# A change to a kernel

A Trainium2 kernel in raw Bass. Each change is traced through the code before it is run; then its result is given, and at the end why.

## The inputs

From the reference program:

~~~python
D_MODEL = 1024
BATCH = 1
SEQ = 512
DEPTH = 2
GRID_W = 64
CTX_LEN = 256
D_MIX = D_MODEL
F_GROUPS = 4
F_GROUP_DIM = 64
F_WIDTH = F_GROUPS * F_GROUP_DIM
MLA_HEADS = 8
QK_NOPE_DIM = 64
QK_ROPE_DIM = 32
V_HEAD_DIM = 64
MLA_WIDTH = MLA_HEADS * V_HEAD_DIM
Q_LORA_RANK = 256
KV_LORA_RANK = 128
CONV_WIDTH = D_MIX - F_WIDTH - MLA_WIDTH
CONV_KERNEL = 31
D_IN = F_WIDTH + Q_LORA_RANK + KV_LORA_RANK + QK_ROPE_DIM + 2 * CONV_WIDTH
SPLITS = (F_WIDTH,
          F_WIDTH + Q_LORA_RANK,
          F_WIDTH + Q_LORA_RANK + KV_LORA_RANK,
          F_WIDTH + Q_LORA_RANK + KV_LORA_RANK + QK_ROPE_DIM)
D_FF = 4 * D_MODEL
N_MOD = 6
ROPE_BASE = 10000.0
ROPE_AXIS_DIM = QK_ROPE_DIM // 2
ATTN_SCALE = (QK_NOPE_DIM + QK_ROPE_DIM) ** -0.5
Q_BLOCK = 128
EPS = 1e-6
HEAD_DIM = 64
ROPE_THETA = 10000.0
DIFF_HEADS = 4
DIFF_QK_DIM = HEAD_DIM
DIFF_V_DIM = 2 * HEAD_DIM
GQA_Q_HEADS = 8
GQA_KV_HEADS = 2
GQA_GROUP = GQA_Q_HEADS // GQA_KV_HEADS
SGU_DIM = D_MODEL
CONV_W = 3
def setup_inputs(seed=0):
    out = dict(first_inputs(seed))
    for name, value in second_inputs(seed + 1).items():
        if name != "x":
            out[name + "_2"] = value
    return out
def setup_inputs(seed=0):
    import zlib
    import numpy as np
    out = dict(_drawn_inputs(seed))
    spreads = {}
    factors = {'ctx': 4.949,
     'norm1_g': 4.986,
     'q_norm_g': 8.0,
     'kv_norm_g': 8.0,
     'b_dw': 8.0,
     'conv_ln_g': 6.729,
     'conv_ln_b': 8.0,
     'diff_lq1_2': 2.945,
     'diff_lk1_2': 2.75,
     'diff_lq2_2': 3.609,
     'diff_lk2_2': 3.099,
     'diff_subln_2': 4.478,
     'gqa_q_norm_2': 8.0,
     'gqa_k_norm_2': 8.0,
     'sgu_b_s_2': 2.717,
     'ffn_conv_b_2': 7.018,
     'sgu_v_norm_2': 3.3}
    for name, (base, spread) in spreads.items():
        noise = np.random.default_rng([zlib.crc32(name.encode()), seed]).standard_normal(out[name].shape)
        drawn = base * np.exp(spread * noise) if base else spread * noise
        out[name] = __import__('jax').numpy.asarray(drawn.astype(out[name].dtype))
    for name, factor in factors.items():
        out[name] = (out[name] * factor).astype(out[name].dtype)
    return out
~~~

## The kernel

This version passes the check below. Parts that the changes do not touch are left out, as marked.

~~~python
from contextlib import ExitStack
import numpy as np
import concourse.bass as bass
from concourse import mybir
F32 = mybir.dt.float32
F32R = mybir.dt.float32r
ACT = mybir.ActivationFunctionType
ALU = mybir.AluOpType
AX = mybir.AxisListType
P = 128
D = 1024
KD = D // P
NC_, NX = 256, 512
T = NC_ + NX
CTX, LAT, ALL = (0, NC_), (NC_, T), (0, T)
# ... lines 16 to 18 left out
TAPS = 31
PAD = TAPS // 2
# ... lines 21 to 26 left out
QUARTERS, QK = 4, 8
# ... lines 28 to 33 left out
VEC_SIZES = [("bias", 4 * CH), ("norm1", 16), ("norm2", 16), ("fin1", 8), ("qn", 4), ("kvn", 2),
             ("dw", 4 * TAPS), ("bdw", 4), ("lng", 4), ("lnb", 4), ("mixn", 16), ("ffnn", 16),
# ... lines 36 to 41 left out
NVEC = _at
# ... lines 43 to 54 left out
MOD_TILES = 4 * CH
RAW = 4
# ... lines 57 to 60 left out
MOD_GROUP = 2 * KD
MOD_RING = 2
# ... lines 63 to 66 left out
def two_towers(nc, a):
    ctx = ExitStack()
    with ctx:
# ... lines 70 to 72 left out
        def at(name, cols, dt=F32, offset=None):
# ... lines 74 to 77 left out
        res, _ = at("residual", KD * T)
# ... lines 79 to 81 left out
        hid_lo_f, _ = at("hidden_lo", QK * T, F32R)
        raw, _ = at("w_raw", RAW * 1024)
        whi, _ = at("w_hi", 2 * 1024, F32R)
        wlo, _ = at("w_lo", 2 * 1024, F32R)
        mod_w, _ = at("mod_w", MOD_RING * 1024)
        small_w, _ = at("small_w", 4096)
        vec, _ = at("vectors", NVEC)
        mod, _ = at("modulation", 2 * MOD_TILES)
        cvec, _ = at("conditions", 2 * D)
        dots, _ = at("modulation_dots", 2 * MOD_GROUP)
        coef, _ = at("coefficients", 64)
        ident, _ = at("identity", P)
        ones, _ = at("ones", P)
        halves, _ = at("half_ones", P)
        swap, _ = at("pair_swap", P)
        chan_dft, _ = at("channel_dft", 256)
        rstd, _ = at("rstd", T)
        tmp, _ = at("scratch", 2 * T)
        rope, _ = at("rope", 2 * NX)
        rtmp, o_rtmp = at("rope_scratch", NX)
        tiny, _ = at("tiny", 64)
        rtmp_b = at("product_scratch", 2 * NX, mybir.dt.bfloat16, o_rtmp)[0][:, :]
        cbuf, _ = at("mixer_space", 2 * QK * T, F32, o_c)
        h_f, _ = at("in_hi_space", KD * T, F32, o_hi)
        l_f, _ = at("in_lo_space", KD * T, F32, o_lo)
        res3 = res[:, :].rearrange("p (k t) -> p k t", k=KD)
        hi3 = hi_f[:, :].rearrange("p (k t) -> p k t", k=KD)
        lo3 = lo_f[:, :].rearrange("p (k t) -> p k t", k=KD)
# ... lines 110 to 120 left out
        wf = small_w[:, 3072:3584].rearrange("p (m k c) -> p m k c", m=2, k=2)
        wp = small_w[:, 3584:4096].rearrange("p (m k c) -> p m k c", m=2, k=2)
        def region(first, k, width):
            return cbuf[:, first:first + k * width].rearrange("p (k t) -> p k t", k=k)
        cq = region(0, 2, T)
        ckv = region(1536, 1, T)
        u_pad = region(2304, 2, UW)
        conv = region(3930, 2, CW)
        sgate = region(3930, 2, T)
        v1 = region(5496, 6, 512)
        qbuf = region(8568, 2, T)
        kbuf = region(10104, 2, T)
        zf = qbuf
        tap_scratch = cbuf[:, 11640:12288]
        dft_x = h_f[:, 1536:1536 + 4096].rearrange("p (s k n) -> p s k n", s=2, k=4)
        dft_c = l_f[:, 4608:4608 + 1024].rearrange("p (s k n) -> p s k n", s=2, k=2)
        ab = l_f[:, 1536:1536 + 3072].rearrange("p (k n) -> p k n", k=6)
        pt1 = [h_f[:, 6 * T:8 * T].rearrange("p (i q) -> p i q", i=12),
               l_f[:, 6 * T:8 * T].rearrange("p (i q) -> p i q", i=12)]
        q2 = region(0, 8, NX)
        k2 = region(4096, 5, T)
        v2 = region(4096 + 3840, 6, 640)
# ... lines 143 to 159 left out
        def bank(b, r0=0, r1=P, c0=0, c1=512):
            return psum[r0:r1, b, c0:c1]
# ... lines 162 to 165 left out
        def both(layer_segs):
            return [(CTX, 0), (LAT, 1)] if layer_segs == ALL else [(CTX, 0)] if layer_segs == CTX else [(LAT, 1)]
        def w(t):
            return t[1] - t[0]
# ... lines 170 to 187 left out
        late = {n: sem(f"{n}_loaded") for n in ("dft", "small_w", "rope2", "context2", "sgu")}
# ... lines 189 to 230 left out
        def per_layer(names):
            return [{n: sem(f"{n}_{i}") for n in names} for i in (0, 1)]
        m1 = per_layer(["ckv_in", "ckv_sum", "lora_sums", "lora_ready", "v_mm", "v_cp",
                        "ab_mm", "ab_cp", "y_mm", "y_cp", "f_mm", "f_hi", "f_lo",
                        "u_ready", "u_act", "ln", "p_mm", "p_hi", "p_lo"])
        att_names = ["scores", "maxed", "exped", "p_ready", "turned", "ev",
                     "pv", "pv_hi", "pv_lo", "proj", "proj_act", "proj_dve"]
        att = [{n: sem(f"att{i}_{n}") for n in att_names[:9 if i == 2 else None]} for i in range(3)]
        s2 = {n: sem("b2_" + n) for n in ["sq", "sum", "normed", "perm", "roped",
                                          "sub_sq", "sub_sum", "sub_ln", "sub_r", "mixed", "mix_t", "mix_hi",
                                          "mix_lo", "sv_sq", "sv_sum", "ws_r", "gated", "g_ready", "prod", "f_hi", "f_lo", "sv",
                                          "lam"]}
        def mod_first(k):
            return cbuf[:, k * 2048:(k + 1) * 2048] if k < 6 else l_f[:, (k - 6) * 2048:(k - 5) * 2048]
# ... lines 245 to 247 left out
        def mla_plan(layer):
            units, rounds = [], 0
            for h in range(HEADS):
                chunks = ([(0, NC_)] if layer == 0 else []) + [(NC_, T), (NC_ + 256, T)]
                for n, (q0, nk) in enumerate(chunks):
                    units.append(dict(h=h, q0=q0, nk=nk, first=n == 0, turn=rounds,
                                      rounds=nk // 256))
                    rounds += nk // 256
            return units
        def pair_plan():
            pairs, groups = [], []
            turns = pvs = 0
            def group(tile, q0, kind, looks):
                nonlocal turns, pvs
                gr = dict(tile=tile, q0=q0, kind=kind, pv=pvs)
                pvs += 2
                groups.append(gr)
                for j in range(2):
                    for n, (qt, kt) in enumerate(looks):
                        post = "plain" if len(looks) == 1 else ("first", "second")[n]
                        rows = [slice(64 * side, 64 * side + 64) for side in range(2)]
                        pairs.append(dict(
                            group=gr, half=j, post=post, last=j == 1 and n == len(looks) - 1,
                            turn=None if post == "first" else turns,
                            q=[q2[r, qt, q0 + j * P:q0 + (j + 1) * P] for r in rows],
                            k=[k2[r, kt, :] for r in rows]))
                        turns += post != "first"
# ... lines 275 to 280 left out
            sums = [[] for _ in range(len(pairs) + 2)]
# ... lines 282 to 292 left out
        def projections(layer):
            keys = [("k", (0, 512)), ("k", (512, T))]
            queries = [("q", LAT)] + ([("q", CTX)] if layer == 0 else [])
            early = [(h, [x]) for h in range(2) for x in keys]
            seq = early + [(h, [x]) for h in range(2) for x in queries]
            before, behind = {}, {}
            per = len(plans[layer]) // HEADS
            for h in range(2, HEADS):
                at = (h - 1) * per - 2
                if layer == 0:
                    order = [(at, behind, queries[:1]), (at + 1, behind, keys[:1]),
                             (at + 2, behind, keys[1:] + queries[1:])]
                else:
                    order = [(at, behind, queries[:1]), (at + 1, before, keys[1:]),
                             (at + 1, behind, keys[:1])]
                for d, side, group in order:
                    side[d] = len(seq)
                    seq.append((h, group))
            ready = [max(n for n, (h, _) in enumerate(seq) if h == x) + 1 for x in range(HEADS)]
            roped = [min(n for n, (h, g) in enumerate(seq) if h == x and g[0] == ("q", LAT)) + 1
                     for x in range(HEADS)]
            return seq, before, behind, ready, roped
# ... lines 315 to 321 stand in the diff
                    if 0 <= d - LN_FROM[layer] - 2 * g < 3]
        flat = psum[:, :, :].rearrange("p b c -> p (b c)")
        def p_out(m, seg):
            return bank(3 + 2 * m + (seg == CTX), c1=w(seg))
        def mla_slot(i):
            return tmp2[:, i, :] if i < 2 else small_w[:, 2560:2560 + T] if i == 2 else rstd[:, :]
        def mla_scores(half, nk):
            if nk == T:
                return flat[:, half * T:half * T + T]
            return flat[:, 1024 * half:1024 * half + nk]
        def conv_of(c, seg):
            o = 0 if seg == CTX else NC_ + PAD
# ... lines 334 to 336 left out
        def ffn_marks():
            marks, count = {}, 0
            for layer in (0, 1):
                for part, kk in enumerate(FFN_PARTS):
                    for m in range(8):
                        if (m + 1) * kk % 8:
                            count += 1
                            marks[layer, part, m] = count
# ... lines 345 to 348 left out
        def _(sp):
# ... lines 350 to 393 left out
            sp.dma_start(rope[:, 0:NX], a["rope1"]).then_inc(loaded, 16)
            sp.dma_start(small_w[:, :], a["small_w"][0]).then_inc(loaded, 16)
            m0 = MOD_GROUP
            for layer in (0, 1):
# ... lines 398 to 404 left out
                if layer:
                    sp.dma_start(res3[:, :, 0:NC_], a["context2"]).then_inc(late["context2"], 16)
                sp.dma_start(h_f[:, 1536:1536 + 4096], a["dft_x"]).then_inc(late["dft"], 16)
                sp.dma_start(l_f[:, 4608:4608 + 1024], a["dft_c"]).then_inc(late["dft"], 16)
# ... lines 409 to 413 left out
                if layer == 0:
                    sp.dma_start(small_w[:, :], a["small_w"][1]).then_inc(late["small_w"], 16)
                else:
                    sp.dma_start(rope[:, :], a["rope2"]).then_inc(late["rope2"], 16)
# ... lines 418 to 432 left out
            for part, kk in enumerate(FFN_PARTS):
# ... lines 434 to 438 left out
                for j in range(kk):
                    w_step(n + j, (n + j) % 4)
                    if part and j < MOD_DOWN:
# ... lines 442 to 444 left out
            sp.dma_start(small_w[:, 0:512], a["w_s"]).then_inc(late["sgu"], 16)
            sp.dma_start(small_w[:, 512:1024], a["b_s"]).then_inc(late["sgu"], 16)
# ... lines 447 to 451 left out
        def _(pool):
            def w_low(n, j, free):
# ... lines 454 to 456 left out
                nc.gpsimd.tensor_tensor(wlo[:, (j % 2) * 1024:(j % 2 + 1) * 1024], raw3[:, j, :],
                                        whi[:, (j % 2) * 1024:(j % 2 + 1) * 1024].bitcast(F32),
                                        ALU.subtract).then_inc(lo_ready, 1)
# ... lines 460 to 469 left out
            def tap(layer, k):
                x0 = NC_ + PAD if layer else 0
                parts = [(x0, CW)] if layer else [(0, CW // 2), (CW // 2, CW)]
                for a0, a1 in parts:
                    src = u_pad[:, 1, a0 + k:a1 + k]
                    wt = V("dw", (2 * layer + 1) * TAPS + k)
                    dst = conv[:, 1, a0:a1]
                    if k == 0:
                        pooled.mark(nc.gpsimd.tensor_scalar(dst, src, wt, V("bdw", 2 * layer + 1),
                                                            ALU.mult, ALU.add))
                        continue
                    pooled.wait()
                    prod = tap_scratch[:, 0:a1 - a0]
                    pooled.mark(nc.gpsimd.tensor_scalar(prod, src, wt, None, ALU.mult))
                    pooled.wait()
                    last = nc.gpsimd.tensor_tensor(dst, dst, prod, ALU.add)
                    if k == TAPS - 1 and a1 == CW:
                        last.then_inc(tapped, 1)
                    else:
                        pooled.mark(last)
# ... lines 490 to 492 left out
            for layer in (0, 1):
# ... lines 494 to 498 left out
                for k in range(TAPS):
                    tap(layer, k)
            w_lows(n, N_TILES)
        @block.scalar
        def _(act):
            chain = Chain(act, a_chain)
            def split(n, shift=0):
# ... lines 506 to 509 left out
                nc.scalar.activation(whi[:, (j % 2) * 1024:(j % 2 + 1) * 1024], raw3[:, j, :],
                                     ACT.Copy).then_inc(hi_ready, 1)
# ... lines 512 to 545 left out
            def shifted(cols, shifts, k0=0, k1=KD, between=None):
                segs = both(cols)
                for k in range(k0, k1):
                    act.wait_ge(scaled, 8 * hi_v[0] + k + 1)
                    for (s0, s1), b in segs:
                        last = nc.scalar.activation(hi3[:, k, s0:s1], tmp2[:, k % 2, s0:s1],
# ... lines 552 to 558 left out
            def copy_out(t, dst, cols, func=ACT.Copy):
                segs = both(cols)
                for (s0, s1), b in segs:
# ... lines 562 to 575 left out
            for layer in (0, 1):
# ... lines 577 to 609 left out
                act.wait_ge(s["lora_ready"], 1)
# ... lines 611 to 615 left out
                copy_out(t0 + 8, lambda x, y: zf[:, 0, x:y], cols)
# ... lines 617 to 619 left out
                copy_out(t0 + 9, lambda x, y: zf[:, 1, x:y], cols)
                sa = att[layer]
                units = plans[layer]
                n_units = len(units)
                seq, before, behind, _, _ = projections(layer)
                def proj_ev(n):
                    h, group = seq[n]
                    act.wait_ge(sa["proj"], n + 1)
                    for i, (kind, (x, y)) in enumerate(group):
                        c = place_of(group, i)
                        r = 96 if kind == "q" else 64
                        dst = (qbuf if kind == "q" else kbuf)[0:r, h % 2, x:y]
                        if (kind, (x, y)) == ("q", LAT):
                            if h:
                                act.wait_ge(sa["proj_dve"], h)
                            nc.scalar.activation(rtmp[96:128, :], bank(7, 96, 128), ACT.Copy,
                                                 scale=-MLA_SCALE)
                        last = nc.scalar.activation(dst, bank(7, 0, r, c, c + y - x), ACT.Copy,
                                                    scale=-MLA_SCALE if kind == "q" else 1.0)
                    last.then_inc(sa["proj_act"], 1)
                for k in range(6):
                    act.wait_ge(s["v_mm"], k + 1)
                    nc.scalar.activation(v1[:, k, :], bank(6 + k % 2), ACT.Copy).then_inc(s["v_cp"], 1)
                toks = range(0 if layer == 0 else 2, 6)
# ... lines 644 to 667 stand in the diff
                    if u >= 2:
                        act.wait_ge(sa["turned"], units[u - 2]["turn"] + units[u - 2]["rounds"])
                    for half in range(2):
                        i = 2 * u + half
                        nc.scalar.activation(mla_slot(i % 4)[:, 0:un["nk"]], mla_scores(half, un["nk"]),
                                             ACT.Exp, bias=tiny[:, 4 + i % 4:5 + i % 4], scale=-1.0,
                                             accum_out=tiny[:, 8 + i % 4:9 + i % 4])\
                          .then_inc(sa["exped"], 1)
                def ev(u):
                    for r in range(units[u]["rounds"]):
# ... lines 678 to 680 left out
                        nc.scalar.activation(pt1[u % 2][:, 4 * r:4 * r + 4, :],
                                             bank(3 + r).rearrange("p (i q) -> p i q", i=4), ACT.Copy)\
                          .then_inc(sa["ev"], 1)
                def pv_hi(u):
# ... lines 685 to 687 left out
                    for half in range(2):
                        x = un["q0"] + half * P
                        last = nc.scalar.activation(hi3[r0:r0 + 64, 2 + un["h"] // 2, x:x + P],
                                                    bank(6, 64 * half, 64 * half + 64, 0, P), ACT.Copy)
# ... lines 692 to 701 left out
                def conv_silu():
                    segs = [LAT, CTX] if layer == 0 else [LAT]
                    act.wait_ge(s["ln"], 5 * len(segs))
                    for seg in segs:
                        for c in range(2):
                            last = nc.scalar.activation(conv_of(c, seg), conv_of(c, seg), ACT.Silu,
# ... lines 708 to 714 stand in the diff
                    if d - 1 in behind:
                        proj_ev(behind[d - 1])
                    if d in before:
                        proj_ev(before[d])
                    if d == n_units:
                        conv_silu()
                    if d + 1 < n_units:
                        exps(d + 1)
# ... lines 723 to 726 left out
                for m in range(2):
                    act.wait_ge(s["p_mm"], m + 1)
                    for seg, b in both(cols):
                        last = nc.scalar.activation(hi3[:, 6 + m, seg[0]:seg[1]], p_out(m, seg), ACT.Copy)
# ... lines 731 to 743 left out
                def quarter(i, last_one=False):
                    for j in range(MLP_STEPS):
# ... lines 746 to 751 left out
                        if j < 8:
# ... lines 753 to 756 left out
                            for (s0, s1), b in both(cols):
# ... lines 758 to 761 left out
                            nc.scalar.activation(hid_hi3[:, j, c0:c1], tmp2[:, j % 2, c0:c1], ACT.Copy)\
                              .then_inc(hid_hi, 1)
                            if last_one and layer:
                                if j == 0:
                                    act.wait_ge(late["context2"], 16)
# ... lines 767 to 810 left out
            shifted(CTX, shift2, 0, 2)
            v = 6
            for j in range(QK_TILES):
# ... lines 814 to 834 left out
                if j < 3:
                    shifted(CTX, shift2, (2, 3, 6)[j], (3, 6, KD)[j])
            for c in range(V_TILES):
# ... lines 838 to 851 left out
                nc.scalar.activation(dst, src, ACT.Copy).then_inc(drained[t % 2], 1)
# ... lines 853 to 869 left out
            def pair_ev(d):
# ... lines 871 to 874 left out
                for r in range(3):
                    act.wait_ge(sa["turned"], 3 * pr["turn"] + r + 1)
                    act.wait_ge(sa["pv"], pr["group"]["pv"])
                    nc.scalar.activation(pair_pt[:, 4 * r:4 * r + 4, x:x + P],
                                         bank(4 + r).rearrange("p (i q) -> p i q", i=4), ACT.Copy)\
                      .then_inc(sa["ev"], 1)
            def pair_hi(gr, side, e):
# ... lines 882 to 888 left out
                nc.scalar.activation(dst, src, ACT.Copy).then_inc(sa["pv_hi"], 1)
            pair_exp(0)
            for d in range(n_pairs + 2):
                if d:
                    for gr, side, e, _ in pair_sums[d - 1]:
# ... lines 894 to 929 left out
            def ffn(layer, tb):
                nf = N_FFN[layer]
                pair0 = 0
                for part, kk in enumerate(FFN_PARTS):
# ... lines 934 to 937 left out
                    with act.Fori(0, kk // 2) as i:
                        for j in range(4):
# ... lines 940 to 950 left out
                            if is_up:
                                act.wait_ge(drained[(t - 1) % 2], i * 2 + ((t - 1) // 2 + 1))
                                nc.scalar.activation(gates[:, q, :], gates[:, q, :], ACT.Silu)\
                                  .then_inc(s2["f_hi"], 1)
                                act.wait_ge(s2["prod"], i * 2 + (e0 + q + 1))
                                act.wait_ge(loaded, 16 * 5)
                                nc.scalar.activation(
                                    hid_hi_f[:, bass.ds(i * 2 * NX + q * NX, NX)],
                                    prods[:, q, :], ACT.Copy).then_inc(hid_hi, 1)
# ... lines 960 to 1011 left out
            for c in range(8):
                act.wait_ge(s2["gated"], c + 1)
                nc.scalar.activation(mix_hi[:, c, :], su[:, c, :], ACT.Copy).then_inc(s2["mix_hi"], 1)
# ... lines 1015 to 1027 left out
        def _(pe):
            def tile(n, j, t, cols, rhs_hi, rhs_lo, per_k=None, first=True):
                pe.wait_ge(lo_ready, n + 1)
                if first:
                    slot_free(t)
                for k in range(8):
                    if per_k:
                        per_k(k)
                    for wt, x in ((whi3, rhs_hi), (whi3, rhs_lo), (wlo3, rhs_hi)):
                        for (s0, s1), b in both(cols):
# ... lines 1038 to 1041 left out
            def pair(n, t, cols, ready):
                for k in range(8 + PAIR_LAG):
                    for i, kk in enumerate((k, k - PAIR_LAG)):
# ... lines 1045 to 1052 left out
                        for q, (wt, x) in enumerate(((whi3, hi3), (whi3, lo3), (wlo3, hi3))):
                            for (s0, s1), b in both(cols[i]):
# ... lines 1055 to 1059 left out
            def token_major(n, toks, b0, off, ready=None):
                for h in range(2):
# ... lines 1062 to 1064 left out
                    for k in range(4):
# ... lines 1066 to 1068 left out
                        for tok in range(toks):
                            xs = slice(off + tok * P, off + (tok + 1) * P)
                            for q, (x, wt) in enumerate(((hi3, w_hi), (lo3, w_hi), (hi3, w_lo))):
# ... lines 1072 to 1089 left out
            def in_hi(k, x, y):
                return hi3[:, k, x:y]
            def in_lo(k, x, y):
                return lo3[:, k, x:y]
# ... lines 1094 to 1108 left out
            for layer in (0, 1):
# ... lines 1110 to 1132 left out
                pe.wait_ge(s["lora_ready"], 1)
                if layer:
                    pe.wait_ge(late["small_w"], 16)
# ... lines 1136 to 1142 left out
                n_units = len(units)
                seq, before, behind, heads_ready, _ = projections(layer)
                def project(n):
                    h, group = seq[n]
                    if n:
                        pe.wait_ge(sa["proj_act"], n)
                    for i, (kind, (x, y)) in enumerate(group):
                        c = place_of(group, i)
                        if kind == "q":
                            for k in range(2):
                                mm = pe.matmul(bank(7, c0=c, c1=c + y - x), uq[:, h, k, :], cq[:, k, x:y],
                                               start=(k == 0), stop=(k == 1))
                        else:
                            mm = pe.matmul(bank(7, 0, 64, c, c + y - x), uk[:, h, :], ckv[:, 0, x:y],
                                           start=True, stop=True)
                    mm.then_inc(sa["proj"], 1)
                toks = range(0 if layer == 0 else 2, 6)
                pe.wait_ge(drained[0], (t0 + 10) // 2)
                pe.wait_ge(drained[1], (t0 + 10) // 2)
                for i, k in enumerate(toks):
                    if i >= 2:
                        pe.wait_ge(s["ab_cp"], i - 1)
                    for c in range(2):
                        mm = pe.matmul(bank(i % 2, c0=256 * c, c1=256 * c + 256),
                                       zf[:, c, k * P:(k + 1) * P], chan_dft[:, :], start=True, stop=True)
# ... lines 1168 to 1205 stand in the diff
                        pe.wait_ge(sa["exped"], 2 * u)
                    if un["first"]:
                        pe.wait_ge(sa["proj_act"], heads_ready[un["h"]])
                        pe.wait_ge(sa["proj_dve"], un["h"] + 1)
                    for half in range(2):
                        q = qbuf[0:96, un["h"] % 2, un["q0"] + half * P:un["q0"] + half * P + P]
                        cuts = (0, 512 if half == 0 else 256, T) if un["nk"] == T else (0, un["nk"])
                        for n, (x, y) in enumerate(zip(cuts, cuts[1:])):
                            mm = pe.matmul(mla_scores(half, un["nk"])[:, x:y], q,
                                           kbuf[0:96, un["h"] % 2, x:y], start=True, stop=True)
                            if half == 1 and n == 0:
# ... lines 1217 to 1222 stand in the diff
                        before = [x for x in units[:u] if x["rounds"] > r]
                        if before:
                            pe.wait_ge(sa["ev"], before[-1]["turn"] + r + 1)
                        for i in range(4 * r, 4 * r + 4):
                            k, p = i // 2, mla_slot((2 * u + i % 2) % 4)
                            mm = pe.transpose(bank(3 + r, c0=i % 4 * P, c1=i % 4 * P + P),
                                              p[:, k * P:(k + 1) * P], ident[:, :])
                        mm.then_inc(sa["turned"], 1)
                def pv(u):
# ... lines 1232 to 1234 left out
                    n = un["nk"] // P
# ... lines 1236 to 1243 left out
                def pe_ln(g, seg, stage):
                    if stage == 0:
                        if g == 0:
                            pe.wait_ge(sa["proj_act"], len(seq))
# ... lines 1248 to 1253 left out
                                           start=(c == 0), stop=(c == 1))
                        mm.then_inc(s["u_ready"], 1)
                    elif stage == 1:
                        pe.wait_ge(s["ln"], 5 * g + 2)
                        for c in range(2):
# ... lines 1259 to 1269 stand in the diff
                    if d:
                        pv(d - 1)
                    if d < n_units:
                        turn(d)
                    if d in behind:
                        project(behind[d])
                    for x in ln_stages(layer, d):
                        pe_ln(*x)
                def p_sums():
                    pe.wait_ge(s["u_act"], 1)
                    for m in range(2):
                        for seg, b in both(cols):
# ... lines 1282 to 1285 left out
                def mixed_ready(k):
                    if k == 2:
                        pe.wait_ge(sa["pv_lo"], n_units * 3 // 4)
                    if k == 5:
                        pe.wait_ge(sa["pv_lo"], n_units)
# ... lines 1291 to 1301 left out
                def quarter(i, first=False):
                    if first:
                        pair(n1, t1, (cols, cols),
                             lambda k: pe.wait_ge(norm_out, 8 * (2 * layer + 1) + k + 1))
                    for j in range(2 if first else 0, MLP_STEPS):
# ... lines 1307 to 1309 left out
                        hi_, lo_ = (hi3, lo3) if j < 8 else (hid_hi3, hid_lo3)
                        for k in range(8):
                            if j == 8:
                                pe.wait_ge(hid_ready, i * 8 + (e0 + k + 1))
                            for q, (wt, x) in enumerate(((whi3, hi_), (whi3, lo_), (wlo3, hi_))):
                                for (s0, s1), b in both(cols):
# ... lines 1316 to 1319 left out
                quarter(0, first=True)
# ... lines 1321 to 1376 left out
            for tok in range(6):
                b, c0 = 4 + tok // 3, tok % 3 * P
                for k in range(8):
                    for q, (x, wt) in enumerate(((hi3, whi3), (lo3, whi3), (hi3, wlo3))):
# ... lines 1381 to 1392 left out
            def pair_scores(d):
# ... lines 1394 to 1396 left out
                for b in (0, 1):
                    for side in range(2):
                        mm = pe.matmul(bank(2 * side + b, c1=384), pr["q"][side],
                                       pr["k"][side][:, 384 * b:384 * b + 384], start=True, stop=True)
                        if b:
                            mm.then_inc(sa["scores"], 1)
# ... lines 1403 to 1551 left out
        def _(dve):
            chain = Chain(dve, d_chain)
            out_v = [0]
            def norm(v, cols, gains, shifts, between=None):
                segs = both(cols)
# ... lines 1557 to 1559 left out
                def low(k):
                    dve.wait_ge(norm_hi, 8 * o + k + 1)
                    for (s0, s1), b in segs:
                        last = nc.vector.scalar_tensor_tensor(
                            lo3[:, k, s0:s1], tmp2[:, k % 2, s0:s1], shifts(k, 1 - b),
                            hi3[:, k, s0:s1].bitcast(F32), ALU.add, ALU.subtract)
                    last.then_inc(norm_out, 1)
                for k in range(KD):
                    if k >= 2:
                        dve.wait_ge(norm_out, 8 * o + k - 1)
                    for (s0, s1), b in segs:
# ... lines 1571 to 1613 left out
            def add_residual(t, m, cols, block_, chunk):
                for (s0, s1), b in both(cols):
# ... lines 1616 to 1664 left out
            for layer in (0, 1):
# ... lines 1666 to 1696 left out
                def tap(k):
                    if k:
                        chain.wait(last_tap[0])
                    dst = conv[:, 0, x0:CW]
                    src = u_pad[:, 0, x0 + k:CW + k]
                    wt = V("dw", 2 * layer * TAPS + k)
                    if k == 0:
                        ins = nc.vector.tensor_scalar(dst, src, wt, V("bdw", 2 * layer), ALU.mult, ALU.add)
                    else:
                        ins = nc.vector.scalar_tensor_tensor(dst, src, wt, dst, ALU.mult, ALU.add)
                    if k == TAPS - 1:
                        ins.then_inc(s["u_ready"], 1)
                    else:
                        last_tap[0] = chain.mark(ins)
                def gated(k):
# ... lines 1712 to 1714 left out
                    for seg, b in both(cols):
                        o = PAD if seg == CTX else PAD + NC_ + PAD
# ... lines 1717 to 1725 left out
                nc.vector.scalar_tensor_tensor(ckv[:, 0, :], ckv[:, 0, :], V("kvn", layer), rstd[:, :],
                                               ALU.mult, ALU.mult).then_inc(s["lora_ready"], 1)
# ... lines 1728 to 1730 left out
                gated(1)
                some_mods(9, 16)
                if MOD_IN[layer]:
                    mod_out(m0, MOD_IN[layer], group, True)
                    m0 += MOD_IN[layer]
# ... lines 1736 to 1759 stand in the diff
                per = n_units // HEADS
                q_landed = projections(layer)[4]
                def rope_q(h):
                    dve.wait_ge(sa["proj_act"], q_landed[h])
                    q = qbuf[64:96, h % 2, NC_:T]
                    chain.mark(nc.vector.tensor_tensor(q, q, rope3[64:96, 0, :], ALU.mult))
                    chain.mark(nc.vector.tensor_tensor(rtmp[64:96, :], rtmp[96:128, :],
# ... lines 1767 to 1773 stand in the diff
                        dve.wait_ge(sa["scores"], i + 1)
                        nc.vector.tensor_reduce(tiny[:, 4 + i % 4:5 + i % 4],
                                                mla_scores(half, units[u]["nk"]), AX.X, ALU.min)\
                          .then_inc(sa["maxed"], 1)
                def weigh(u):
                    for i in (2 * u, 2 * u + 1):
                        dve.wait_ge(sa["exped"], i + 1)
                        r = tiny[:, 24 + i % 4:25 + i % 4]
                        chain.mark(nc.vector.reciprocal(r, tiny[:, 8 + i % 4:9 + i % 4]))
                        chain.wait()
                        p = mla_slot(i % 4)[:, 0:units[u]["nk"]]
                        nc.vector.tensor_scalar(p, p, r, None, ALU.mult).then_inc(sa["p_ready"], 1)
                def pv_lo(u):
# ... lines 1787 to 1789 left out
                    for half in range(2):
                        x = un["q0"] + half * P
                        last = nc.vector.tensor_tensor(
                            lo3[r0:r0 + 64, 2 + un["h"] // 2, x:x + P],
                            bank(6, 64 * half, 64 * half + 64, 0, P),
                            hi3[r0:r0 + 64, 2 + un["h"] // 2, x:x + P].bitcast(F32), ALU.subtract)
                    last.then_inc(sa["pv_lo"], 1)
                def dve_ln(g, seg, stage):
# ... lines 1798 to 1803 left out
                        last.then_inc(s["ln"], 1)
                    elif stage == 2:
                        dve.wait_ge(s["ln"], 5 * g + 4)
                        for c in range(2):
                            last = nc.vector.scalar_tensor_tensor(
# ... lines 1809 to 1820 stand in the diff
                    if (d + 1) % per == 0 and 2 <= (d + 1) // per + 1 < HEADS:
# ... lines 1822 to 1828 stand in the diff
                        pv_lo(d - 1)
                for m in range(2):
                    dve.wait_ge(s["p_hi"], m + 1)
                    for seg, b in both(cols):
                        last = nc.vector.tensor_tensor(lo3[:, 6 + m, seg[0]:seg[1]], p_out(m, seg),
                                                       hi3[:, 6 + m, seg[0]:seg[1]].bitcast(F32),
                                                       ALU.subtract)
# ... lines 1836 to 1859 left out
                def quarter(i, last_one=False):
                    half[1] = i * per
                    def low(j):
                        dve.wait_ge(hid_hi, i * 8 + (e0 + j + 1))
                        nc.vector.tensor_tensor(hid_lo3[:, j, c0:c1], tmp2[:, j % 2, c0:c1],
                                                hid_hi3[:, j, c0:c1].bitcast(F32), ALU.subtract)\
                          .then_inc(hid_ready, 1)
                    for j in range(MLP_STEPS):
# ... lines 1868 to 1884 left out
                        if j < 8:
                            dve.wait_ge(relued, i * 8 + (e0 + j + 1))
                            for (s0, s1), b in both(cols):
# ... lines 1888 to 1938 left out
            norm(5, CTX, border_gain, border_shift,
# ... lines 1940 to 1951 left out
            dve.wait_ge(late["rope2"], 16)
# ... lines 1953 to 1962 left out
            chain.mark(nc.vector.tensor_tensor(coef[:, 5:6], coef[:, 1:2], coef[:, 0:1], ALU.subtract))
# ... lines 1964 to 1970 left out
            def pair_max(d):
                for side in range(2):
                    i = 2 * d + side
                    dve.wait_ge(sa["scores"], i + 1)
# ... lines 1975 to 1992 left out
            def pair_lo(gr, e):
# ... lines 1994 to 1996 left out
                nc.vector.tensor_tensor(mix_lo[:, 4 + gr["tile"], x], bank(7, c1=P),
                                        mix_hi[:, 4 + gr["tile"], x].bitcast(F32), ALU.subtract)\
                  .then_inc(sa["pv_lo"], 1)
            pair_max(0)
            for d in range(n_pairs + 2):
                if d < n_pairs:
                    pair_weigh(d)
                if d:
                    for gr, side, e, _ in pair_sums[d - 1]:
# ... lines 2006 to 2037 left out
            def ffn(layer, tb, m0=None, group=None):
                nf = N_FFN[layer]
                pair0 = 0
                for part, kk in enumerate(FFN_PARTS):
# ... lines 2042 to 2044 left out
                    with dve.Fori(0, kk // 2) as i:
                        for j in range(4):
# ... lines 2047 to 2054 left out
                            side.then_inc(s2["f_lo"], 1)
                            dve.wait_ge(s2["f_lo"], i * 4 + (2 * e0 + j + 1))
# ... lines 2057 to 2060 left out
                            if is_up:
                                dve.wait_ge(s2["f_hi"], i * 2 + (e0 + q + 1))
# ... lines 2063 to 2066 left out
                                nc.vector.tensor_tensor(
                                    hid_lo_f[:, bass.ds(i * 2 * NX + q * NX, NX)], prods[:, q, :],
                                    hid_hi_f[:, bass.ds(i * 2 * NX + q * NX, NX)].bitcast(F32),
                                    ALU.subtract).then_inc(hid_ready, 1)
# ... lines 2071 to 2078 left out
                    for m in range(8):
# ... lines 2080 to 2086 left out
                        if end % 8:
                            dve.wait_ge(p_chain, marks[layer, part, m])
# ... lines 2089 to 2107 left out
            dve.wait_ge(late["sgu"], 32)
# ... lines 2109 to 2163 left out
def stream_tiles(i):
# ... lines 2165 to 2177 left out
        for part in range(QUARTERS):
# ... lines 2179 to 2192 left out
        for half in (range(4), range(4, 8)):
# ... lines 2194 to 2199 left out
    def ffn(l):
        up, down = i["ffn_w_up_2"][l], i["ffn_w_down_2"][l]
        first = 0
# ... lines 2203 to 2212 left out
        for half in (range(4), range(4, 8)):
# ... lines 2214 to 2241 left out
        half = turn(i[name][0])
# ... lines 2243 to 2248 left out
        for tap in range(3):
# ... lines 2250 to 2268 left out
def shape_tables():
# ... lines 2270 to 2275 left out
    c1, s1 = np.cos(a1), np.sin(a1)
# ... lines 2277 to 2281 left out
    half = np.eye(P).reshape(2, 2, 32, P)[:, ::-1].reshape(P, P)
    def dft(n):
# ... lines 2284 to 2322 left out
~~~

## The check

Each version is built for the chip and then run in the instruction-level simulator with its race detector on. The run must end, and the outputs must be finite and agree with the reference within bounds. A version can fail by a data race, a semaphore race, a deadlock, NaN or inf, wrong values, a read of memory that it has not written, or a refusal by the build. The simulator fills memory that was never written with NaN and refuses most reads of bytes that still belong to an earlier tile.

## Change 1, to the kernel above

~~~diff
--- before.py
+++ after.py
@@ -315,7 +315,15 @@
         def place_of(group, i):
             return sum(w(x) for _, x in group[:i])
         LN_FROM = (19, 12)
-        EARLY_TAPS = ((0, 24), (15, TAPS))
+        TAPS_BEFORE = [dict(queries=0, rope0=11, rope1=12, minimum=14, weigh=15, fourier=21),
+                       dict(queries=15, rope0=30, minimum=TAPS, weigh=TAPS, rope1=TAPS, fourier=TAPS)]
+        def fourier_out(m, seg):
+            return bank(3 + m if seg == LAT else 5 + m, c1=w(seg))
+        def early_pieces(layer, slots):
+            toks = 6 if layer == 0 else 4
+            todo = list(range(toks - 1, 8 if layer == 0 else 6))
+            each = -(-len(todo) // slots)
+            return [todo[each * i:each * i + each] for i in range(slots)]
         def ln_stages(layer, d):
             segs = [LAT, CTX] if layer == 0 else [LAT]
             return [(g, seg, d - LN_FROM[layer] - 2 * g) for g, seg in enumerate(segs)
@@ -644,24 +652,8 @@
                 for i, k in enumerate(toks):
                     act.wait_ge(s["ab_mm"], i + 1)
                     nc.scalar.activation(ab[:, k, :], bank(i % 2), ACT.Copy).then_inc(s["ab_cp"], 1)
-                    if 1 <= i <= 3:
+                    if i:
                         proj_ev(i - 1)
-                proj_ev(3)
-                for c in range(2):
-                    act.wait_ge(s["y_mm"], c + 1)
-                    for seg, b in both(cols):
-                        last = nc.scalar.activation(zf[:, c, seg[0]:seg[1]],
-                                                    bank(2 + c if b else 4 + c, c1=w(seg)), ACT.Copy)
-                    last.then_inc(s["y_cp"], 1)
-                for m in range(2):
-                    act.wait_ge(s["f_mm"], m + 1)
-                    for seg, b in both(cols):
-                        last = nc.scalar.activation(hi3[:, m, seg[0]:seg[1]],
-                                                    bank(m if b else 6 + m, c1=w(seg)), ACT.Copy)
-                    last.then_inc(s["f_hi"], 1)
-                first = min(behind.values())
-                for n in range(4, first):
-                    proj_ev(n)
                 def exps(u):
                     un = units[u]
                     act.wait_ge(sa["maxed"], 2 * u + 2)
@@ -708,7 +700,23 @@
                                                         bias=V("lnb", 2 * layer + c))
                     last.then_inc(s["u_act"], 1)
                     act.preload_act_table_set(ROOTS)
-                exps(0)
+                segs = both(cols)
+                pieces = early_pieces(layer, 2 * len(segs))
+                for c in range(2):
+                    for _ in segs:
+                        for n in pieces.pop(0):
+                            proj_ev(n)
+                    if c:
+                        exps(0)
+                    act.wait_ge(s["y_mm"], c + 1)
+                    for seg, _ in segs:
+                        last = nc.scalar.activation(zf[:, c, seg[0]:seg[1]], fourier_out(c, seg), ACT.Copy)
+                    last.then_inc(s["y_cp"], 1)
+                for m in range(2):
+                    act.wait_ge(s["f_mm"], m + 1)
+                    for seg, _ in segs:
+                        last = nc.scalar.activation(hi3[:, m, seg[0]:seg[1]], fourier_out(m, seg), ACT.Copy)
+                    last.then_inc(s["f_hi"], 1)
                 for d in range(n_units + 1):
                     if d:
                         ev(d - 1)
@@ -1168,38 +1176,13 @@
                     mm.then_inc(s["ab_mm"], 1)
                     if i == 1:
                         pe.wait_ge(s["v_cp"], 6)
-                    if 1 <= i <= 3:
+                    if i:
+                        if i == 5:
+                            pe.wait_ge(s["lora_ready"], 3)
                         project(i - 1)
-                project(3)
                 pe.wait_ge(s["v_cp"], 6)
                 pe.wait_ge(s["lora_ready"], 3)
                 pe.wait_ge(s["ab_cp"], len(toks))
-                pe.wait_ge(late["dft"], 32 * (layer + 1))
-                for c in range(2):
-                    for seg, b in both(cols):
-                        first, table = (0, dft_c) if seg == CTX else (2, dft_x)
-                        nk = w(seg) // P
-                        for k in range(nk):
-                            for part in range(2):
-                                mm = pe.matmul(bank(2 + c if b else 4 + c, c1=w(seg)),
-                                               ab[:, first + k, 256 * c + 128 * part:
-                                                  256 * c + 128 * part + 128],
-                                               table[:, part, k, :], start=(k == 0 and part == 0),
-                                               stop=(k == nk - 1 and part == 1))
-                    mm.then_inc(s["y_mm"], 1)
-                pe.wait_ge(s["y_cp"], 2)
-                pe.wait_ge(sa["proj_act"], 4)
-                for m in range(2):
-                    for seg, b in both(cols):
-                        for c in range(2):
-                            mm = pe.matmul(bank(m if b else 6 + m, c1=w(seg)), wf[:, m, c, :],
-                                           zf[:, c, seg[0]:seg[1]], start=(c == 0), stop=(c == 1))
-                    mm.then_inc(s["f_mm"], 1)
-                pe.wait_ge(s["f_lo"], 2)
-                first = min(behind.values())
-                half = 4 + (first - 4) // 2
-                for n in range(4, half):
-                    project(n)
                 def scores(u):
                     un = units[u]
                     if u:
@@ -1217,6 +1200,36 @@
                                 mm.then_inc(sa["scores"], 1 if un["nk"] == T else 2)
                     if un["nk"] == T:
                         mm.then_inc(sa["scores"], 1)
+                segs = both(cols)
+                pieces = early_pieces(layer, 2 * len(segs))
+                for c in range(2):
+                    for seg, _ in segs:
+                        for n in pieces.pop(0):
+                            project(n)
+                        if c == 0:
+                            pe.wait_ge(late["dft"], 32 * (layer + 1))
+                        first, table = (0, dft_c) if seg == CTX else (2, dft_x)
+                        nk = w(seg) // P
+                        for k in range(nk):
+                            for part in range(2):
+                                mm = pe.matmul(fourier_out(c, seg),
+                                               ab[:, first + k, 256 * c + 128 * part:
+                                                  256 * c + 128 * part + 128],
+                                               table[:, part, k, :], start=(k == 0 and part == 0),
+                                               stop=(k == nk - 1 and part == 1))
+                    mm.then_inc(s["y_mm"], 1)
+                    if c == 0:
+                        scores(0)
+                for m in range(2):
+                    for c in range(2):
+                        if m == 0:
+                            pe.wait_ge(s["y_cp"], c + 1)
+                        for seg, _ in segs:
+                            mm = pe.matmul(fourier_out(m, seg), wf[:, m, c, :],
+                                           zf[:, c, seg[0]:seg[1]], start=(c == 0), stop=(c == 1))
+                    mm.then_inc(s["f_mm"], 1)
+                scores(1)
+                pe.wait_ge(s["f_lo"], 2)
                 def turn(u):
                     pe.wait_ge(sa["p_ready"], 2 * u + 2)
                     for r in range(units[u]["rounds"]):
@@ -1259,11 +1272,8 @@
                             mm = pe.matmul(bank(7, c1=w(seg)), ones[:, :], u_pad[:, c, 0:w(seg)],
                                            start=(c == 0), stop=(c == 1))
                         mm.then_inc(s["ln"], 1)
-                scores(0)
-                for n in range(half, first):
-                    project(n)
                 for d in range(n_units + 1):
-                    if d + 1 < n_units:
+                    if d and d + 1 < n_units:
                         scores(d + 1)
                     if d in before:
                         project(before[d])
@@ -1736,24 +1746,18 @@
                     group += 1
                 for i in (0, 1):
                     dve.wait_ge(drained[i], (t0 + 6) // 2)
-                for k in range(EARLY_TAPS[layer][0]):
-                    tap(k)
+                taken = [0]
+                def taps(until):
+                    for k in range(taken[0], until):
+                        tap(k)
+                    taken[0] = until
+                taps(TAPS_BEFORE[layer]["queries"])
                 dve.wait_ge(s["lora_sums"], 2)
                 c0, c1 = cols
                 for k in range(2):
                     nc.vector.scalar_tensor_tensor(cq[:, k, c0:c1], cq[:, k, c0:c1],
                                                    V("qn", 2 * layer + k), rstd[:, c0:c1],
                                                    ALU.mult, ALU.mult).then_inc(s["lora_ready"], 1)
-                for k in range(*EARLY_TAPS[layer]):
-                    tap(k)
-                for m in range(2):
-                    dve.wait_ge(s["f_hi"], m + 1)
-                    for seg, b in both(cols):
-                        last = nc.vector.tensor_tensor(lo3[:, m, seg[0]:seg[1]],
-                                                       bank(m if b else 6 + m, c1=w(seg)),
-                                                       hi3[:, m, seg[0]:seg[1]].bitcast(F32),
-                                                       ALU.subtract)
-                    last.then_inc(s["f_lo"], 1)
                 sa = att[layer]
                 units = plans[layer]
                 n_units = len(units)
@@ -1767,7 +1771,6 @@
                                                        rope3[96:128, 0, :], ALU.mult))
                     chain.wait()
                     nc.vector.tensor_tensor(q, q, rtmp[64:96, :], ALU.add).then_inc(sa["proj_dve"], 1)
-                rope_q(0)
                 def minimum(u):
                     for half in range(2):
                         i = 2 * u + half
@@ -1809,12 +1812,26 @@
                                 conv_of(c, seg), conv_of(c, seg), V("lng", 2 * layer + c),
                                 ckv[:, 0, 0:w(seg)], ALU.mult, ALU.mult)
                         last.then_inc(s["ln"], 1)
+                steps = dict(rope0=lambda: rope_q(0), rope1=lambda: rope_q(1),
+                             minimum=lambda: minimum(0), weigh=lambda: weigh(0))
+                for step, until in TAPS_BEFORE[layer].items():
+                    if step in steps:
+                        taps(until)
+                        steps[step]()
+                taps(TAPS_BEFORE[layer]["fourier"])
+                for m in range(2):
+                    dve.wait_ge(s["f_hi"], m + 1)
+                    for seg, b in both(cols):
+                        last = nc.vector.tensor_tensor(lo3[:, m, seg[0]:seg[1]],
+                                                       fourier_out(m, seg),
+                                                       hi3[:, m, seg[0]:seg[1]].bitcast(F32),
+                                                       ALU.subtract)
+                    last.then_inc(s["f_lo"], 1)
                 tap_loops = LN_FROM[layer]
-                rest = TAPS - EARLY_TAPS[layer][1]
-                minimum(0)
-                rope_q(1)
+                early = TAPS_BEFORE[layer]["fourier"]
+                rest = TAPS - early
                 for d in range(n_units + 1):
-                    if d < n_units:
+                    if 0 < d < n_units:
                         weigh(d)
                     if d + 1 < n_units:
                         minimum(d + 1)
@@ -1822,7 +1839,7 @@
                         rope_q((d + 1) // per + 1)
                     if d < tap_loops:
                         for k in range(rest * d // tap_loops, rest * (d + 1) // tap_loops):
-                            tap(EARLY_TAPS[layer][1] + k)
+                            tap(early + k)
                     for x in ln_stages(layer, d):
                         dve_ln(*x)
                     if d:
~~~

### Trace

1. The hunks, in order.
 - Plan: `EARLY_TAPS` gives way to `TAPS_BEFORE`; `fourier_out` (banks 3, 4 for LAT, 5, 6 for CTX) and `early_pieces` are new.
 - ACT: `proj_ev(i - 1)` now runs for every `i >= 1`. The y copies (into `zf`) and f copies (into `hi3`) move later, mixed with the remaining `proj_ev` and `exps(0)`.
 - PE: `project(i - 1)` runs for every `i >= 1`, with a `lora_ready` wait at `i == 5`. The y matmuls are interleaved with `project` and `scores(0)`, the f matmuls follow, then `scores(1)` and the `f_lo` wait.
 - PE main loop: `scores(0)` is gone from its front, and `scores(d + 1)` is skipped at d = 0.
 - DVE: taps are cut by `TAPS_BEFORE`; `rope_q(0)`, `rope_q(1)`, `minimum(0)` and `weigh(0)` come before the f low parts; the tap remainder is renumbered.

2. Which projection goes where? In layer 0 `seq` starts with four key entries (0 to 3), then 4 = (head 0, q LAT), 5 = (head 0, q CTX), 6 = (head 1, q LAT), 7 = (head 1, q CTX). Six toks run `project(0..4)`. `todo = range(5, 8)`, 4 slots, `each` = 1, so the pieces are [5], [6], [7], []. In layer 1, 4 and 5 are the two q LAT entries; four toks run 0 to 2; `todo` = 3, 4, 5; 2 slots, `each` = 2, giving [3, 4], [5]. Every early entry runs once, and PE and ACT take them in the same order. The first later entry is 8 (layer 0) or 6 (layer 1), which matches `behind`.

3. Do the PSUM banks clash? `ab` uses banks 0, 1; `project` uses 7; `scores` uses columns within banks 0 to 2; y and f use 3 to 6. `scores(0)` comes after `pe.wait_ge(s["ab_cp"], len(toks))`, which frees banks 0 and 1. Bank 6 held v tiles, freed by `pe.wait_ge(s["v_cp"], 6)`. For f, m = 0 overwrites banks 3 and 5 after `y_cp` >= 1, the copy of y c = 0. By m = 1, `y_cp` >= 2 has been met, so banks 4 and 6 are free. `turn(0)` writes bank 3 only after `f_lo` >= 2. The accumulation groups lie in separate banks, so interleaving c and seg clears no other group's written bits.

4. Does anything wait in a circle in layer 0? DVE `rope_q(0)` needs `proj_act` >= 5 (entry 4). ACT `proj_ev(6)` needs `proj_dve` >= 1, which `rope_q(0)` gives. `rope_q(1)` needs `proj_act` >= 7, supplied before the y_mm wait. PE `scores(0)` needs `proj_act` >= 6 and `proj_dve` >= 1. `minimum(0)` then raises `maxed` to 2, and `exps(0)` raises `exped` to 2 for `weigh(0)` and `scores(1)`. DVE reaches the f low parts afterwards. In layer 1 `proj_ev(5)` waits `proj_dve` >= 1 from `rope_q(0)`, which needs `proj_act` >= 5, already given by entries 3 and 4. No cycle shows.

5. Are the `lora_ready` waits sufficient? The first q projection reads `cq`. In layer 0 that is entry 4 at i = 5, guarded by `pe.wait_ge(s["lora_ready"], 3)`. In layer 1 entries 3 and up come after the same wait below the loop. `cq` is covered.

6. Where do q and y live? The printed definitions are `qbuf = region(8568, 2, T)` and `zf = qbuf`. They are the same bytes, and no hunk changes that. The former order finished f, including the `f_lo` wait, before any query entry (4 and up) was projected; only keys, which go to `kbuf`, ran early. The removed order therefore carried the alias. Question: does the new order still keep them apart?

7. First use of the alias: `proj_ev(4)` writes `qbuf[0:96, 0, 256:768]` while `zf` may still feed the ab matmuls. In layer 0 ACT has passed `act.wait_ge(s["ab_mm"], 6)`, the last ab tile, so those reads are over. In layer 1 entry 4 comes after `ab_mm` >= 4, also the last. This use is ordered.

8. Second use, layer 0, c = 0. ACT runs `proj_ev(5)` and `proj_ev(6)`, so `qbuf[0:96, 0, 0:768]` now holds head 0's q. Then `act.wait_ge(s["y_mm"], 1)`, then `activation(zf[:, c, seg[0]:seg[1]], fourier_out(c, seg), ACT.Copy)` for CTX and LAT. It writes `zf[:, 0, 0:256]` and `zf[:, 0, 256:768]` on all 128 partitions: exactly head 0's queries.

9. On PE, y c = 0 ends with `mm.then_inc(s["y_mm"], 1)`, and next comes `scores(0)`. Unit 0 is head 0, q0 = 0, nk = 256, so it reads `qbuf[0:96, 0, 0:128]` and `[128:256]`. Its waits are `proj_act` >= 6 and `proj_dve` >= 1; u = 0 skips the `exped` wait. None of them concerns `y_cp`.

10. Is the ACT copy held behind those reads by something else? Its one wait is `y_mm` >= 1, raised by a PE instruction before the score matmuls. `exps(0)`, whose `maxed` wait would prove the scores finished, stands in ACT's c = 1 trip, after the c = 0 copy. So the ACT write of `zf[:, 0, 0:256]` and the PE read of the same bytes are unordered both ways. The Trainium skill's architecture page says the engines run in parallel and synchronize only through semaphores, and calls unsynced access to the same memory a hazard. The wait lists alone make the conflict, whatever the timing.

11. Do the values survive if the race goes well? Later units of head 0 read `qbuf[0:96, 0, 256:768]`, and `scores(1)` comes after `y_cp` >= 2, so it reads y in place of q. Head 1's q is likewise overwritten by `zf[:, 1, :]` at c = 1. So finite wrong values would follow even without the overlap in time. Layer 1 repeats the pattern.

12. Remaining places. `exps(0)` uses slots 0 and 1 (`tmp2`). Slot 2, `small_w[:, 2560:3328]`, overlaps `wf` at 3072, but `exps(1)` follows ACT's `f_mm` >= 2, so the `wf` reads are done. The taps total 31 in both layers: 21 + 10 and 31 + 0.

13. Weighing: the y copy against `scores(0)` in layer 0 is unordered on every schedule and is met first; clobbered queries would be seen only in the final comparison. The forecast is a data race on the `qbuf`/`zf` bytes between ACT and PE.

Verdict before the run: it fails with a data race (chance of passing: 3 in 100).

### Result

The version failed with a data race.

~~~text
RaceCondition: Single-core race (core 0)
WRITE(mixer_space_75) without proper synchronization with prior op READ(mixer_space_75) which is PE instruction #569, but this WRITE is only synchronized with PE instructions through #568.
Prior Instruction I-5629 :  PE Matmult wait:S[att0_proj_dve]>=1 out=[dt.float32@psum_set:[[4096, 128], [1, 256]]] in=[dt.float32@mixer_space_75_set+10104:[[12288, 96], [1, 256]], dt.float32@mixer_space_75_set+8568:[[12288, 96], [1, 128]]] start_tensor_calc=True stop_tensor_calc=True tile_size=(128, 128) tile_position=(0, 0) 
Current Instruction I-1770 : ACT Activation wait:S[y_mm_0]>=1 out=[dt.float32@mixer_space_75_set+8568:[[12288, 128], [1, 256]]] in=[dt.float32@psum_set+2560:[[4096, 128], [1, 256]], 0, 1, 0] func=ActivationFunctionType.Copy 
~~~

## Trying a fix

Steps 8 to 11 found this fault. The message's column 8568 is the start of `qbuf` and `zf`: PE #569 is the first score read, waiting `att0_proj_dve`, and the ACT copy waits only `y_mm_0` >= 1. The y copies need bytes apart from both heads' queries.

~~~diff
--- before.py
+++ after.py
@@ -132,4 +132,5 @@
         kbuf = region(10104, 2, T)
         zf = qbuf
+        y_mix = l_f[:, 0:2 * T].rearrange("p (k t) -> p k t", k=2)
         tap_scratch = cbuf[:, 11640:12288]
         dft_x = h_f[:, 1536:1536 + 4096].rearrange("p (s k n) -> p s k n", s=2, k=4)
@@ -711,5 +712,5 @@
                     act.wait_ge(s["y_mm"], c + 1)
                     for seg, _ in segs:
-                        last = nc.scalar.activation(zf[:, c, seg[0]:seg[1]], fourier_out(c, seg), ACT.Copy)
+                        last = nc.scalar.activation(y_mix[:, c, seg[0]:seg[1]], fourier_out(c, seg), ACT.Copy)
                     last.then_inc(s["y_cp"], 1)
                 for m in range(2):
@@ -1227,5 +1228,5 @@
                         for seg, _ in segs:
                             mm = pe.matmul(fourier_out(m, seg), wf[:, m, c, :],
-                                           zf[:, c, seg[0]:seg[1]], start=(c == 0), stop=(c == 1))
+                                           y_mix[:, c, seg[0]:seg[1]], start=(c == 0), stop=(c == 1))
                     mm.then_inc(s["f_mm"], 1)
                 scores(1)
@@ -1821,5 +1822,5 @@
                 taps(TAPS_BEFORE[layer]["fourier"])
                 for m in range(2):
-                    dve.wait_ge(s["f_hi"], m + 1)
+                    dve.wait_ge(s["f_hi"], 2)
                     for seg, b in both(cols):
                         last = nc.vector.tensor_tensor(lo3[:, m, seg[0]:seg[1]],
~~~

The y values move to `l_f[:, 0:1536]`, below `ab` and `dft_c`, so no y copy touches a query. These bytes are also `lo3` tiles 0 and 1. With `f_hi` >= 2 DVE writes them only after both f products have read y; PE raises `f_mm` twice without needing `f_lo`, so no circle arises. The risk is a left-out user of these columns, or a second fault in the new order. Chance of passing: 85 in 100.

The patched version passed the check.

In the passing run the simulator met no race, deadlock or wrong value; the patched version was not run on a chip. It cures the fault: `y_mix` lies in the buffer of `lo3`, apart from `qbuf`, and the new projection and score order stays. The offsets `o_c` and `o_lo` and the other users of those columns stand in left-out lines, so that they do not clash rests on the pass. DVE must wait until both f products are done because `lo3` tiles 0 and 1 are those bytes. The wait for `f_hi` >= 2 does this, but it gives up the overlap of the first low part with ACT's second f copy; waiting for `f_mm` >= 2 before the loop, with `m + 1` kept, would likely do. No run tested the hunks singly.

## Why change 1 failed

A wait on a compute instruction's increment covers the producing engine's compute up to the instruction that increments, and nothing that it issues later. Before the change, PE's `f_lo` wait came ahead of every query projection, so y and q never shared the bytes in time.

A chip would be harmed. The Trainium skill's architecture page says the engines synchronize only through semaphores, and `scores(1)`, after `y_cp` >= 2, reads y in place of q whatever the timing.

The trace in hindsight. The forecast was right. Steps 6 to 10 decided it: the alias, the copy under `y_mm` >= 1 alone, the score read after that increment, and `exps(0)` placed too late. Step 11's second fault, queries replaced by y, follows from the code, but the race stopped the run before it could show; its remark on layer 1 was not reached either. The patched version has neither, since y goes to `y_mix`. Banks and the absence of a cycle, steps 3 and 4, agree with the patched version, which keeps those banks and changes one wait, DVE's on `f_hi`; that says nothing about a chip.

To carry over. When a change reorders stages, list every name that aliases the same buffer. Where the removed order kept their lifetimes apart, check that the new order still does, or that they now use separate bytes.
